# A change to a kernel

A Trainium2 kernel in Tile. Each change is traced through the code before it is run; then its result is given, and at the end why.

## The inputs

From the reference program:

~~~python
D_MODEL = 1024
BATCH = 1
SEQ = 256
DEPTH = 1
MEM_LEN = 256
D_CONV = D_MODEL
CONV_KERNEL = 31
D_SHORT = D_MODEL
SHORT_KERNEL = 3
D_POOL = D_MODEL
POOL_WINDOWS = (2, 4, 8, 16)
N_POOL_GROUPS = 4
POOL_GROUP = D_POOL // N_POOL_GROUPS
N_BRANCHES = 3
D_IN_PROJ = 2 * D_CONV + 3 * D_SHORT + D_POOL + N_BRANCHES * D_MODEL
N_XHEADS = 4
XHEAD_DIM = D_MODEL // N_XHEADS
N_EXPERTS = 32
TOP_K = 4
D_EXPERT = D_MODEL
SWIGLU_LIMIT = 7.0
SWIGLU_ALPHA = 1.702
EXPERT_BLOCK = 128
DEEPNORM_ALPHA = float((2 * DEPTH) ** 0.25)
DEEPNORM_BETA = float((8 * DEPTH) ** -0.25)
LN_EPS = 1e-5
kernel_name = "hybrid_conv_pool_xattn_moe_deepnorm"
~~~

The reference program's inputs, by name, type and shape:

~~~text
x: float32 [1, 256, 1024]
mem: float32 [1, 256, 1024]
mem_ln_g: float32 [1024]
mem_ln_b: float32 [1024]
w_in: float32 [1, 1024, 9216]
b_in: float32 [1, 9216]
conv_a_w: float32 [1, 31, 1024]
conv_a_b: float32 [1, 1024]
ln_a_g: float32 [1, 1024]
ln_a_b: float32 [1, 1024]
w_a_out: float32 [1, 1024, 1024]
b_a_out: float32 [1, 1024]
conv_b_w: float32 [1, 3, 1024]
w_b_out: float32 [1, 1024, 1024]
pool_w: float32 [1, 4, 256, 256]
pool_scale: float32 [1, 1024]
w_mix_out: float32 [1, 1024, 1024]
ln1_g: float32 [1, 1024]
ln1_b: float32 [1, 1024]
w_xq: float32 [1, 1024, 1024]
w_xk: float32 [1, 1024, 1024]
w_xv: float32 [1, 1024, 1024]
w_xo: float32 [1, 1024, 1024]
ln2_g: float32 [1, 1024]
ln2_b: float32 [1, 1024]
router_w: float32 [1, 1024, 32]
router_b: float32 [1, 32]
w_gu: float32 [1, 32, 1024, 2048]
b_gu: float32 [1, 32, 2048]
w_down: float32 [1, 32, 1024, 1024]
b_down: float32 [1, 32, 1024]
ln3_g: float32 [1, 1024]
ln3_b: float32 [1, 1024]
~~~

## The kernel

This version passes the check below. Parts that the changes do not touch are left out, as marked.

~~~python
from contextlib import ExitStack
from collections import deque
import numpy as np
import concourse.bass as bass
import concourse.tile as tile
from concourse import mybir
from concourse.bass import ds
from concourse._compat import with_exitstack
FP = mybir.dt.float32
FR = mybir.dt.float32r
BF = mybir.dt.bfloat16
I32 = mybir.dt.int32
AF = mybir.ActivationFunctionType
OP = mybir.AluOpType
AX = mybir.AxisListType.X
PSUM = bass.MemoryType.PSUM
D = 1024
T = 256
NE = 32
TAPS = 31
CAP = 64
# ... lines 22 to 26 left out
PC = {}
_n = 0
for _name, _w in (("b_in", 72), ("conv_a", 8 * TAPS), ("conv_a_b", 8), ("ln_a_g", 8), ("ln_a_b", 8),
                  ("b_a_out", 8), ("conv_b", 24), ("pool_scale", 8), ("inv", 64), ("mem_g", 8), ("mem_b", 8),
                  ("ln2_g", 8), ("ln2_b", 8), ("router", 256), ("router_b", 32), ("b_gu", 512), ("ln3", 16), ("ln1", 16)):
    PC[_name] = _n
    _n += _w
NPAR = _n
NPAR1 = PC["router"]
# ... lines 36 to 66 left out
UW = 2048
# ... lines 68 to 70 left out
R3, R2, R1 = (f"raw{u % 3}" for u in range(NU - 3, NU))
YS, YN = R1, f"whl{S1}"
NW = NE * 12
FIRST = (("ra0", (0, 1)), ("ra1", (2, 3)), ("rab", (4, 9)), ("re0", (5, 6)), ("re1", (7, 8)), ("C", (10, 11)), ("P", (12, 13)),
         ("raw", (14,)), (f"whl{S3}", (15,)), (f"whl{S2}", (16,)), ("rb", (17,)), ("A", (18, 19)), ("Q", (20, 21)))
WRAP = ("ra0", "ra1", "re0", "re1", "rab", "C", "P", "raw", f"whl{S3}", f"whl{S2}", "rb", "A", "Q")
ONES = ("raw", f"whl{S3}", f"whl{S2}", "rb")
# ... lines 78 to 87 left out
                out.append((h, tuple(range(n, n + w))))
                n += w
    return out
CHUNKS = later_chunks()
assert all(len(c) == 1 or c[0] % 2 == 0 for _, c in CHUNKS)
RE_AT = 106
RE_STEP = 2
EARLY = {u: i for i, u in enumerate(tuple(range(28, 28 + 4 * 10, 4)) + tuple(range(RE_AT, RE_AT + RE_STEP * 8, RE_STEP)))}
RAB_AT = (NU - 11, NU - 10)
C_AT = tuple(range(NU - 8, NU - 4))
P_AT = tuple(range(NU - 4, NU))
SLACK = 4
AHEAD = 3
# ... lines 101 to 106 stand in the diff
HEAD = ((3, 4), (3, 4), (3, 4), (2, 3))
class Paced:
    def __init__(self, engine, clock, key):
        self._e, self._c, self._k = engine, clock, key
    def __getattr__(self, name):
        f = getattr(self._e, name)
        def call(*args, **kw):
            o = kw.get("out", args[0] if args else None)
            n = 1
            for x in o.shape[1:]:
                n *= x
            if self._k == "pe":
# ... lines 119 to 123 left out
            elif self._k == "act":
# ... lines 125 to 137 left out
def trunk(ctx, tc, xT, xn, mem, wd, wm, bdn, par, rows, out, upto=None):
    nc = tc.nc
    clock = {"pe": 6.0, "dve": 4.0, "act": 4.0, "step": 0, "hold": 0}
    POOL, SP = nc.gpsimd, nc.sync
    PE, DVE, ACT = (Paced(e, clock, k) for e, k in ((nc.tensor, "pe"), (nc.vector, "dve"), (nc.scalar, "act")))
    ctx.enter_context(tc.manual_schedule())
    perm = ctx.enter_context(tc.tile_pool(name="perm", bufs=1))
    ringA = ctx.enter_context(tc.tile_pool(name="ringA", bufs=1))
# ... lines 146 to 150 left out
    wp = ctx.enter_context(tc.tile_pool(name="weights", bufs=1))
# ... lines 152 to 158 left out
    raw, whl, whi, wlo = {}, {}, {}, {}
    LOOK = 2
    def load(u):
        raw[u] = wp.tile([128, D], FP, name="raw", tag=f"raw{u % 3}")
        SP.dma_start(out=raw[u], in_=wd[u])
    wpair = wm.rearrange("(n j) p c -> n (j p c)", j=2).rearrange("n (p x) -> n p x", p=128)
    rab = ringA.tile([128, 2, UW], FP, name="rab", tag="rab")
# ... lines 166 to 170 left out
    qt = home("Q", [128, 2, UW], FP, "q_t")
# ... lines 172 to 174 left out
    pieces = (slice(0, 2), slice(2, 5), slice(5, 8))
    SP.dma_start(out=x_raw[:, pieces[0]], in_=xT[:, pieces[0]])
    load(0)
    SP.dma_start(out=x_raw[:, pieces[1]], in_=xT[:, pieces[1]])
    SP.dma_start(out=x_raw[:, pieces[2]], in_=xT[:, pieces[2]])
    load(1)
    pt = perm.tile([128, NPAR], FP, name="par")
    SP.dma_start(out=pt[:, :NPAR1], in_=par[:, :NPAR1])
    load(2)
    memn = ep.tile([128, 2, D], FP, name="memn", tag="e1")
    def mem_load():
        SP.dma_start(out=memn, in_=mem.rearrange("(c p) d -> p c d", p=128))
# ... lines 187 to 206 stand in the diff
    POOL.iota(jp, pattern=[[1, 128]], base=0, channel_multiplier=-1)
    ident = perm.tile([128, 128], FP, name="ident")
    DVE.tensor_scalar(ident, jp, 0.0, None, op0=OP.is_equal)
    ones = perm.tile([128, 128], FP, name="ones")
    DVE.memset(ones, 1.0 / D)
    dummy = perm.tile([128, 1], FP, name="dummy")
    eps = perm.tile([128, 1], FP, name="eps")
    DVE.memset(eps, EPS)
    onesb = perm.tile([128, 128], BF, name="onesb")
    DVE.memset(onesb, 1.0)
    below = perm.tile([128, 128], BF, name="below")
    DVE.tensor_scalar(below, jp, 0.0, None, op0=OP.is_gt)
    slots = perm.tile([128, CAP], FP, name="slots")
    POOL.iota(slots, pattern=[[1, CAP]], base=1, channel_multiplier=0, allow_small_or_imprecise_dtypes=True)
    def split(hi, lo, src):
        ACT.activation(hi, src, AF.Copy)
        DVE.tensor_tensor(lo, src, hi, op=OP.subtract)
# ... lines 224 to 229 left out
    def split_raw(u):
        if u in NATIVE:
            return
        whl[u] = wp.tile([128, 2, D], FR, name="whl", tag=f"whl{SLOT[u]}")
        whi[u], wlo[u] = whl[u][:, 0], whl[u][:, 1]
        split(whi[u], wlo[u], raw[u])
# ... lines 236 to 239 left out
    def ptile(name="pt"):
        return pp.tile([128, 512], FP, name=name, tag="pt", bufs=3)
    def mm_ch(u, hi, lo, rw):
        p = pd()[:, :T]
        if u in NATIVE:
            w = raw[u].rearrange("p (k c) -> p k c", k=8)
# ... lines 246 to 256 left out
    def mm_tok(u, acc, hi, lo, rw, kp, first, last):
        for c in range(2):
            for k in range(2):
                kk = 2 * kp + k
                s, e = first and k == 0, last and k == 1
                ts = slice(c * 128, c * 128 + 128)
                ws = slice(k * 512, k * 512 + 512)
                if u in NATIVE:
                    PE.matmul(acc[c], rw[:, kk, ts], raw[u][:, ws], start=s, stop=e)
                else:
                    PE.matmul(acc[c], hi[:, kk, ts], whi[u][:, ws], start=s, stop=False)
                    PE.matmul(acc[c], lo[:, kk, ts], whi[u][:, ws], start=False, stop=False)
                    PE.matmul(acc[c], hi[:, kk, ts], wlo[u][:, ws], start=False, stop=e)
    def mm_quarter(u, acc, hi, lo, half):
        h = whi[u].rearrange("p (k n) -> p k n", k=4)
        l = wlo[u].rearrange("p (k n) -> p k n", k=4)
        for c in range(2):
            ts = slice(c * 128, c * 128 + 128)
            for k in range(4):
                kk = 4 * half + k
                PE.matmul(acc[c], hi[:, kk, ts], h[:, k, :], start=(kk == 0), stop=False)
                PE.matmul(acc[c], hi[:, kk, ts], l[:, k, :], start=False, stop=False)
                PE.matmul(acc[c], lo[:, kk, ts], h[:, k, :], start=False, stop=(kk == 7))
# ... lines 280 to 285 stand in the diff
        while urgent and clock["dve"] < limit:
            urgent.popleft()()
        while clock["dve"] < limit and conv_step():
            pass
        while bg and clock["dve"] < limit and clock["step"] >= clock["hold"]:
            fn, hold = bg.popleft()
            fn()
            if hold:
                clock["hold"] = clock["step"] + hold
    def flush_bg():
        while conv_step():
            pass
# ... lines 298 to 301 left out
    def at(key, fn):
        later.setdefault(key, []).append(fn)
    def ln_rows(at_, j):
        r = at_.rearrange("p (a d) -> p a d", a=2)
        for a in range(2):
            POOL.dma_start(out=r[:, a, :], in_=rows[2 * j + a:2 * j + a + 1, :].to_broadcast([128, D]))
        return r
    def ln_tiles(n):
        st = perm.tile([128, 2, 2, 6], FP, name=f"st{n}", tag="ln_st")
        mv = perm.tile([128, 2, 2], FP, name=f"mv{n}", tag="ln_mv")
        rs = perm.tile([128, 3, 2], FP, name=f"rs{n}", tag="ln_rs")
        return st, mv, rs
    def ln_part(t, c, h, st):
        DVE.bn_stats(out=st[:, c, h, :], in_=t[:, c, h * 512:(h + 1) * 512])
    def ln_scale(c, st, mv, rs, shift):
        c0, c1 = (c, c + 1) if c is not None else (0, 2)
        for k in range(c0, c1):
            DVE.bn_aggr(out=mv[:, k, :], in_=st[:, k])
        ACT.activation(rs[:, 0, c0:c1], mv[:, c0:c1, 1], AF.Sqrt, bias=eps)
        DVE.reciprocal(rs[:, 1, c0:c1], rs[:, 0, c0:c1])
        if shift:
            DVE.scalar_tensor_tensor(rs[:, 2, c0:c1], mv[:, c0:c1, 0], -1.0, rs[:, 1, c0:c1],
                                     op0=OP.mult, op1=OP.mult)
    def ln_apply(o, t, c, mv, rs, g, b):
        DVE.scalar_tensor_tensor(t[:, c, :], t[:, c, :], mv[:, c, 0:1], g, op0=OP.subtract, op1=OP.mult)
        DVE.scalar_tensor_tensor(o[:, c, :], t[:, c, :], rs[:, 1, c:c + 1], b, op0=OP.mult, op1=OP.add)
    def ln_unit(o, t, c, mv, rs, act):
        if act:
            ACT.activation(o[:, c, :], t[:, c, :], AF.Identity, scale=rs[:, 1, c:c + 1], bias=rs[:, 2, c:c + 1])
        else:
            DVE.tensor_scalar(o[:, c, :], t[:, c, :], mv[:, c, 0:1], rs[:, 1, c:c + 1],
                              op0=OP.subtract, op1=OP.mult)
    def mem_norm(u):
        st, mv, rs = mem_ln = [perm.tile([128] + list(x.shape[1:]), FP, name=f"mem{i}")
                               for i, x in enumerate(ln_tiles(0))]
        def stats(c):
            for h in range(2):
                ln_part(memn, c, h, st)
            DVE.bn_aggr(out=mv[:, c, :], in_=st[:, c])
        def root():
            ACT.activation(rs[:, 0, :], mv[:, :, 1], AF.Sqrt, bias=eps)
        def scale():
            DVE.reciprocal(rs[:, 1, :], rs[:, 0, :])
            DVE.scalar_tensor_tensor(rs[:, 2, :], mv[:, :, 0], -1.0, rs[:, 1, :], op0=OP.mult, op1=OP.mult)
        def turn(j):
            p = ptile("tr").rearrange("p (d t) -> p d t", d=2)
            for c in range(2):
                for d in range(2):
                    k = 2 * j + d
                    PE.transpose(p[:, d, c * 128:(c + 1) * 128], memn[:, c, k * 128:(k + 1) * 128], ident)
# ... lines 352 to 355 left out
            at(("post", u + 12 + j), ev)
        at(("post", u), mem_load)
        at(("post", u + 4), lambda: stats(0))
        at(("post", u + 5), lambda: stats(1))
        at(("post", u + 7), root)
        at(("post", u + 8), scale)
        for c in range(2):
            at(("post", u + 9 + c), lambda c=c: ln_unit(memn, memn, c, mv, rs, True))
        for j in range(4):
            at(("post", u + 11 + j), lambda j=j: turn(j))
    upad = [ep.tile([128, TAPS - 1 + T], FP, name=f"u{i}") for i in range(8)]
    for i in range(8):
        POOL.memset(upad[i][:, :TAPS - 1], 0.0)
# ... lines 369 to 383 left out
    def conv_tap(i, k):
        if (i, k) in prods:
            a = aconv[:, i:i + 2, :]
            DVE.tensor_tensor(a, a, prods.pop((i, k)), op=OP.add)
            return
        for j in (i, i + 1):
            a = aconv[:, j, :]
            DVE.scalar_tensor_tensor(a, upad[j][:, k:k + T], pc("conv_a", j * TAPS + k), a, op0=OP.mult, op1=OP.add)
# ... lines 392 to 394 left out
    def conv_plan():
        while len(active) < 2 and ready:
            active.append(ready.popleft())
        if active:
# ... lines 399 to 402 left out
            elif clock["act"] < clock["pe"] + ASLACK:
# ... lines 404 to 420 left out
    def conv_sum(i):
        if i == 0:
            csum["s"] = upad[0][:, :T]
            DVE.tensor_tensor(csum["s"], aconv[:, 0], aconv[:, 1], op=OP.add)
        else:
            for j in range(2):
                DVE.tensor_tensor(csum["s"], csum["s"], aconv[:, i + j], op=OP.add)
    def ln_a():
# ... lines 429 to 435 left out
        def center():
            for h in range(2):
                s = slice(4 * h, 4 * h + 4)
                DVE.tensor_tensor(aconv[:, s], aconv[:, s], box["p"][:, None, :].to_broadcast([128, 4, T]),
                                  op=OP.subtract)
                ACT.activation(sq[:, s], aconv[:, s], AF.Square)
        def tree():
            DVE.tensor_tensor(sq[:, 0:2], sq[:, 0:2], sq[:, 2:4], op=OP.add)
            DVE.tensor_tensor(sq[:, 4:6], sq[:, 4:6], sq[:, 6:8], op=OP.add)
            DVE.tensor_tensor(sq[:, 0:2], sq[:, 0:2], sq[:, 4:6], op=OP.add)
            DVE.tensor_tensor(sq[:, 0], sq[:, 0], sq[:, 1], op=OP.add)
# ... lines 447 to 453 left out
        def quarter(h):
            s = slice(2 * h, 2 * h + 2)
            DVE.tensor_tensor(aconv[:, s], aconv[:, s], box["r"][:, None, :].to_broadcast([128, 2, T]), op=OP.mult)
            for i in range(2 * h, 2 * h + 2):
                ACT.activation(sq[:, i, :], aconv[:, i, :], AF.Sigmoid, bias=pc("ln_a_b", i), scale=pc("ln_a_g", i))
                DVE.tensor_scalar(box["y"][:, i, :], aconv[:, i, :], pc("ln_a_g", i), pc("ln_a_b", i),
                                  op0=OP.mult, op1=OP.add)
        def finish(h):
            s = slice(2 * h, 2 * h + 2)
            y = box["y"][:, s]
            DVE.tensor_tensor(y, y, sq[:, s], op=OP.mult)
            ACT.activation(an_hi[:, s], y, AF.Copy)
        def rest(h):
            s = slice(2 * h, 2 * h + 2)
            DVE.tensor_tensor(an_lo[:, s], box["y"][:, s], an_hi[:, s], op=OP.subtract)
# ... lines 469 to 483 left out
    wpad = [dp.tile([128, 2, PADW + T], FP, name=f"wp{i}", tag=f"z{i}") for i in (0, 1, 2, 5)]
    for t in wpad:
        POOL.memset(t[:, :, :PADW], 0.0)
# ... lines 487 to 491 left out
    def pool_in(c, p):
        g, j = divmod(c, 2)
# ... lines 494 to 500 left out
        def grow(k, n):
            src, dst = box["src"], wpad[1 + n % 2]
            DVE.tensor_tensor(dst[:, :, PADW:], src[:, :, PADW:], src[:, :, PADW - k:PADW - k + T], op=OP.add)
            box["src"] = dst
        def fin():
            src = box["src"]
            pf = box["pf"] = dp.tile([128, 2, T], FP, name="pf", tag="z4")
            DVE.scalar_tensor_tensor(pf, src[:, :, PADW:], 1.0 / win, cur[:, :, PADW:], op0=OP.mult, op1=OP.subtract)
# ... lines 509 to 511 left out
            DVE.tensor_tensor(pf[:, :, :win], pf[:, :, :win], cur[:, :, PADW:PADW + win], op=OP.subtract)
# ... lines 513 to 536 left out
    POOL.memset(cpt[:, :, :2], 0.0)
# ... lines 538 to 542 left out
    def ev_v(i, p):
        cv = cpt[:, i % 2, :]
        DVE.scalar_tensor_tensor(cv[:, 2:], p, pc("b_in", 32 + i), hold["gc"], op0=OP.add, op1=OP.mult)
        t = hold["c3"] = tmp("c3")
        def taps():
            w = lambda k: pc("conv_b", i * 3 + k)
            ACT.activation(t, cv[:, 0:T], AF.Identity, scale=w(0))
            DVE.scalar_tensor_tensor(t, cv[:, 1:1 + T], w(1), t, op0=OP.mult, op1=OP.add)
            DVE.scalar_tensor_tensor(t, cv[:, 2:2 + T], w(2), t, op0=OP.mult, op1=OP.add)
        pend.append(taps)
    def ev_gate_b(i, p):
        t = tmp("bu")
        DVE.scalar_tensor_tensor(t, p, pc("b_in", 16 + i), hold["c3"], op0=OP.add, op1=OP.mult)
        split_late(bu_hi[:, i, :], bu_lo[:, i, :], t)
    state = {}
    def ev_q(i, p):
        h, j = divmod(i, 2)
        if j == 0:
            state["q", h] = dp.tile([128, 2, T], FP, name="q", tag=f"z{h % 2}")
        ACT.activation(state["q", h][:, j, :], p, AF.Copy, scale=1.0 / 16.0)
# ... lines 563 to 570 left out
        DVE.tensor_reduce(out=mx[:, 0:2], in_=sp, axis=AX, op=OP.max, negate=True)
# ... lines 572 to 578 left out
    def prob_t(h):
        p = ptile("prT").rearrange("p (m t) -> p m t", m=2)
        for mc in range(2):
            for c in range(2):
                PE.transpose(p[:, mc, c * 128:(c + 1) * 128], state["pr", h][:, c, mc * 128:(mc + 1) * 128], ident)
        t = dp.tile([128, 2, T], FP, name="prTs", tag=f"z{4 + h % 2}")
        ACT.activation(t, p, AF.Copy)
# ... lines 586 to 594 left out
    rw = pt[:, PC["router"]:PC["router"] + 256].rearrange("p (k e) -> p k e", k=8)
    spare = pt[:, PC["conv_a"]:PC["conv_a"] + 4 * NE].rearrange("p (b a e) -> p b a e", b=2, a=2)
    swg = spare[:, 0]
    def router_fold():
# ... lines 599 to 602 left out
        DVE.tensor_tensor(rw, rw, pc("ln2_g", 0, 8)[:, :, None].to_broadcast(sh3), op=OP.mult)
        for a, src in enumerate((rw, wb)):
            DVE.tensor_reduce(out=sw[:, a, :], in_=src.rearrange("p k e -> p e k"), axis=AX, op=OP.add)
        state["sw"] = sw
    def router_sums():
        p = ptile("sw")[:, :2 * NE].rearrange("p (a e) -> p a e", a=2)
        PE.matmul(p, ones, state["sw"], start=True, stop=True)
        DVE.tensor_scalar(swg[:, 0, :], p[:, 0, :], float(D), None, op0=OP.mult)
        DVE.scalar_tensor_tensor(swg[:, 1, :], p[:, 1, :], float(D), pc("router_b", 0, NE), op0=OP.mult, op1=OP.add)
    def ln2_stats(c, q):
        DVE.bn_stats(out=state["st2"][:, c, q, :], in_=state["x1"][:, c, q * T:(q + 1) * T])
    def router_turn(j):
        x1 = state["x1"]
        p = pd("tr").rearrange("p (d t) -> p d t", d=2)
        for c in range(2):
            for d in range(2):
                k = 2 * j + d
                PE.transpose(p[:, d, c * 128:(c + 1) * 128], x1[:, c, k * 128:(k + 1) * 128], ident)
        rT = state["rT", j] = dp.tile([128, 2, T], FP, name="rT", tag=f"z{j}")
        ACT.activation(rT[:, 0], p[:, 0], AF.Copy)
        DVE.tensor_copy(out=rT[:, 1], in_=p[:, 1])
# ... lines 624 to 629 left out
    def residual(base, acc, s, c):
        DVE.scalar_tensor_tensor(base[:, c, s], base[:, c, s], ALPHA, acc, op0=OP.mult, op1=OP.add)
    ring = {}
    pools = {}
    waiting = deque()
    def by_partition(to, of):
        to = to.rearrange("p (j f u r) -> p j u f r", j=2, f=2, u=2)
        of = of.rearrange("p (u f r j) -> p j u f r", u=2, f=2, j=2)
        return [(to[:, j], of[:, j]) for j in range(2)]
    def src(n, a, b):
        o = (n % 2) * UW
        return wpair[n // 2, :, o + a:o + b]
    def new_home(h):
        if h == "raw":
            return [wp.tile([128, D], FP, name="ring", tag=t) for t in (R3, R2)]
        pool = ringA if h.startswith("ra") else pools["re"] if h.startswith("re") else pools["rb"] if h == "rb" \
            else wp if h.startswith("whl") else bp
        return pool.tile([128, UW] if h in ONES else [128, 2, UW], FP, name="ring", tag=h)
    homes = {"rab": rab}
    def place(h, n, i):
# ... lines 650 to 652 left out
        if h == "raw":
            ring[n] = t
        else:
            v = t if h in ONES else t[:, i]
            ring[n] = [v[:, k * D:(k + 1) * D] for k in range(2)]
    def half_load(n, k):
        SP.dma_start(out=ring[n][k], in_=src(n, k * D, (k + 1) * D))
    def chunk_load(h, units, fresh=True):
        if fresh:
            homes.pop(h, None)
        for i, n in enumerate(units):
            place(h, n, i)
        if h == "raw" or units[-1] >= NW - 4:
            for n in units:
                for k in range(2):
                    half_load(n, k)
        elif len(units) == 1:
            SP.dma_start(out=homes[h], in_=src(units[0], 0, UW))
        else:
            SP.dma_start(out=homes[h].rearrange("p j c -> p (j c)"), in_=wpair[units[0] // 2])
# ... lines 673 to 675 left out
    def evac(u, kind, arg, p):
        if kind == "in":
            if arg < 8:
                state["pa"] = p
            elif arg < 16:
                i = arg - 8
                sg = sigm(p, arg, tmp("sg"))
                DVE.scalar_tensor_tensor(upad[i][:, TAPS - 1:], state["pa"], pc("b_in", i), sg,
                                         op0=OP.add, op1=OP.mult)
# ... lines 685 to 688 left out
            elif arg < 24:
                ev_gate_b(arg - 16, p)
            elif arg < 32:
                ev_gate_c(arg - 24, p)
            elif arg < 40:
                ev_v(arg - 32, p)
            elif arg < 48:
                pool_in(arg - 40, p)
            elif arg < 56:
                sigm(p, arg, state["sa"][:, arg - 48, :])
            elif arg < 64:
# ... lines 700 to 702 left out
            else:
# ... lines 704 to 706 left out
                DVE.tensor_tensor(m[:, i, :], m[:, i, :], state["t"], op=OP.add)
        elif kind == "xk":
            ACT.activation(state["K"][:, arg, :], p, AF.Copy)
        elif kind == "b_out":
            state["yb"] = p
        elif kind == "a_out":
            t = tmp("ya")
            DVE.scalar_tensor_tensor(t, p, pc("b_a_out", arg), state["sa"][:, arg, :], op0=OP.add, op1=OP.mult)
            DVE.tensor_tensor(m[:, arg, :], m[:, arg, :], t, op=OP.add)
            split_late(state["m_hi"][:, arg, :], state["m_lo"][:, arg, :], m[:, arg, :])
        elif kind == "xq":
# ... lines 718 to 721 left out
    def step(u):
# ... lines 723 to 736 left out
        elif kind == "pool":
            mm_pool(u, arg)
        elif kind == "xr":
            q, half = arg
            if half == 0:
                state["acc", q] = [pd("acc")[:, :T] for _ in range(2)]
            mm_quarter(u, state["acc", q], state["o_hi"], state["o_lo"], half)
            if half:
                for c in range(2):
                    residual(state["x1"], state["acc", q][c], slice(q * T, (q + 1) * T), c)
                    if q == 2 or c == 0:
                        ln2_stats(c, q)
        else:
            kp, h = arg
            if kp == 0:
                state["acc", h] = [pd("acc") for _ in range(2)]
            acc = state["acc", h]
            if kind == "xv":
                if arg == (0, 0):
                    kv = home("P", [128, 2, UW], FP, "kv")
                    state["K"] = kv[:, 0].rearrange("p (k t) -> p k t", k=8)
                    state["V"] = kv[:, 1].rearrange("p (c d) -> p c d", c=2)
                mm_tok(u, acc, state.get("mem_hi"), state.get("mem_lo"), memT, kp, kp == 0, kp == 3)
                if kp == 3:
                    for c in range(2):
                        ACT.activation(state["V"][:, c, h * 512:(h + 1) * 512], acc[c], AF.Copy)
            else:
                hi, lo = (state["m_hi"], state["m_lo"]) if kind == "mix" else (state["o_hi"], state["o_lo"])
                mm_tok(u, acc, hi, lo, None, kp, kp == 0, kp == 3)
                if kp == 3:
                    if h == 0:
                        state["ln"] = ln_tiles(1 if kind == "mix" else 2)
                    for c in range(2):
                        residual(state["x1"], acc[c], slice(h * 512, (h + 1) * 512), c)
                    for c in range(2):
                        if kind == "mix":
                            ln_part(state["x1"], c, h, state["ln"][0])
# ... lines 774 to 778 left out
        for f in later.pop(("post", u), []):
# ... lines 780 to 783 left out
    for h in range(4):
        u = first["xq", 2 * h + 1]
        at(("post", u + 1), lambda h=h: scores(h))
        at(("post", u + HEAD[h][0]), lambda h=h: prob_t(h))
        at(("post", u + HEAD[h][1]), lambda h=h: pv(h))
    def ln1_tail():
        x1, (st, mv, rs) = state["x1"], state["ln"]
        ln_scale(None, st, mv, rs, False)
        for c in range(2):
            DVE.tensor_scalar(x1[:, c, :], x1[:, c, :], mv[:, c, 0:1], rs[:, 1, c:c + 1],
                              op0=OP.subtract, op1=OP.mult)
    def ln1_affine(c):
        x, r = state["x1"][:, c, :], state["rows1"]
        DVE.tensor_tensor(x, x, r[:, 0, :], op=OP.mult)
        DVE.tensor_tensor(x, x, r[:, 1, :], op=OP.add)
    def ln1_transpose(js):
        if 0 in js:
            _, state["x1_hi"], state["x1_lo"] = hi_lo("C", "x1_hl")
        for j in js:
            p = ptile("tr").rearrange("p (d t) -> p d t", d=2)
            for c in range(2):
                for d in range(2):
                    k = 2 * j + d
                    PE.transpose(p[:, d, c * 128:(c + 1) * 128], state["x1"][:, c, k * 128:(k + 1) * 128], ident)
            s = slice(2 * j, 2 * j + 2)
# ... lines 809 to 813 left out
            DVE.tensor_tensor(state["x1_lo"][:, s, :], t, state["x1_hi"][:, s, :], op=OP.subtract)
    at(("post", first["mix", (3, 1)]), ln1_tail)
    for c in range(2):
        at(("post", first["xq", 0] + AFFINE + c), lambda c=c: ln1_affine(c))
    at(("post", first["mix", (1, 0)]), router_fold)
    at(("post", first["mix", (3, 0)]), router_sums)
# ... lines 820 to 824 left out
    at(("post", first["xr", (2, 1)]), lambda: router_early((0, 1), ()))
    at(("post", first["xr", (3, 0)]), lambda: router_early((2,), (0, 1)))
    def mem_split(j):
        if j == 0:
            _, state["mem_hi"], state["mem_lo"] = hi_lo("A", "mem_hl")
        s = slice(2 * j, 2 * j + 2)
        split(state["mem_hi"][:, s], state["mem_lo"][:, s], memT[:, s])
    for j in range(4):
        at(("post", first["mix", (0, 0)] + MEM_H[j]), lambda j=j: mem_split(j))
    def rows2_scale():
        ACT.activation(state["rows2"], state["rows2"], AF.Copy, scale=ALPHA)
    at(("post", first["xq", 6]), rows2_scale)
    def preload(func):
        ACT.activation(dummy, eps, func)
    at(("post", first["xo", (3, 0)]), lambda: preload(AF.Sqrt))
    for back, js in TURNS:
        at(("post", first["xq", 0] - back), lambda js=js: ln1_transpose(js))
    keep_warm(pd("warm"), WARM[0])
# ... lines 843 to 847 left out
    for u in range(NU):
        kind, arg = ORDER[u]
        if u in EARLY:
            n, k = divmod(EARLY[u], 2)
            if k == 0:
                h, us = next((h, us) for h, us in FIRST if n in us)
                place(h, n, us.index(n))
            half_load(n, k)
        for at_, n0, h in ((RAB_AT, 9, "rab"), (C_AT, 10, "C"), (P_AT, 12, "P")):
            if u in at_:
                n, k = divmod(at_.index(u), 2)
                n += n0
                if k == 0:
                    if n0 > 9 and n == n0:
                        homes.pop(h, None)
                    place(h, n, 1 if n == 9 else n - n0)
                half_load(n, k)
# ... lines 865 to 872 stand in the diff
            state["sa"] = sa
        if (kind, arg) == ("a_out", 0):
            flush_bg()
            _, state["m_hi"], state["m_lo"] = hi_lo("C", "m_hl")
        if (kind, arg) == ("mix", (0, 0)):
            early.close()
            pools["re"] = ctx.enter_context(tc.tile_pool(name="ringE", bufs=1, side="right", reuse_waits="tile"))
            state["x1"] = qt[:, 0].rearrange("p (c d) -> p c d", c=2)
            POOL.dma_start(out=state["x1"], in_=xn.rearrange("(c p) d -> p c d", p=128))
        if (kind, arg) == ("mix", (2, 1)):
            state["rows1"] = ln_rows(rab[:, 1], 0)
        if (kind, arg) == ("xq", 0):
# ... lines 885 to 888 left out
    x1, (st, mv, rs) = state["x1"], state["ln"]
# ... lines 890 to 893 left out
    for c in range(2):
        DVE.bn_aggr(out=mv[:, c, :], in_=state["st2"][:, c])
    ACT.activation(rs[:, 0, :], mv[:, :, 1], AF.Sqrt, bias=eps)
    logits = state["lp"][:NE, :T]
    r2 = state["rows2"]
    dense.close()
    pools["rb"] = ctx.enter_context(tc.tile_pool(name="ringB", bufs=1, reuse_waits="tile"))
    mw = ctx.enter_context(tc.tile_pool(name="moew", bufs=1, reuse_waits="tile"))
    lgT = mw.tile([128, 512], FP, name="lgT", tag="hs")[:NE, :T]
    ACT.activation(lgT, logits, AF.Copy)
    mq = ctx.enter_context(tc.tile_pool(name="mpsum", bufs=1, space=PSUM, reuse_waits="tile"))
# ... lines 905 to 907 left out
    for h in ("raw", f"whl{S3}", f"whl{S2}", "rb", "A"):
        chunk_load(*waiting.popleft())
    last_chunk = waiting.popleft()
# ... lines 911 to 913 left out
    def used(n):
        while waiting and holds[waiting[0][0]] <= n:
            h, us = waiting.popleft()
            chunk_load(h, us)
            holds[h] = us[-1]
    yn_t = wp.tile([128, 2, D], FP, name="yn", tag=YN)
    yn = [yn_t[:, c] for c in range(2)]
    DVE.reciprocal(rs[:, 1, :], rs[:, 0, :])
    DVE.scalar_tensor_tensor(rs[:, 2, :], mv[:, :, 0], -1.0, rs[:, 1, :], op0=OP.mult, op1=OP.mult)
    lbase = spare[:, 1]
    for c in range(2):
        DVE.scalar_tensor_tensor(lbase[:, c, :], swg[:, 0, :], rs[:, 2, c:c + 1], swg[:, 1, :], op0=OP.mult, op1=OP.add)
    for c in range(2):
        for q in range(2):
            s = slice(q * 512, q * 512 + 512)
            for o, i_ in by_partition(yn[c][:, s], x1[:, c, s]):
                ACT.activation(o, i_, AF.Identity, scale=rs[:, 1, c:c + 1], bias=rs[:, 2, c:c + 1])
    def misc(name="mi"):
        return mq.tile([128, 512], FP, name=name, tag="mi")
    acc = [[mq.tile([128, 512], FP, name=f"acc{c}{h}") for h in range(2)] for c in range(2)]
    lq = misc("lg")
    keep_warm(acc[0][0], WARM[1])
    for c in range(2):
        PE.transpose(lq[:, c * NE:(c + 1) * NE], lgT[:, c * 128:(c + 1) * 128], ident[:NE, :NE])
# ... lines 938 to 944 left out
    POOL.memset(lgp[:, :, NE:], ABSENT)
    POOL.memset(need[:, :, 4:], ABSENT)
    lg = lgp[:, :, :NE]
    for c in range(2):
        DVE.scalar_tensor_tensor(lg[:, c, :], lq[:, c * NE:(c + 1) * NE], rs[:, 1, c:c + 1], lbase[:, c, :],
                                 op0=OP.mult, op1=OP.add)
    for c in range(2):
        DVE.max(out=m8[:, c, :], in_=lg[:, c, :])
    DVE.tensor_copy(out=need[:, :, :4], in_=m8[:, :, :4])
    for c in range(2):
        DVE.match_replace(rep[:, c, :], need[:, c, :], lgp[:, c, :], CHOSEN)
    selb = rt("selb", BF)
    DVE.tensor_scalar(selb, rep[:, :, :NE], CHOSEN, None, op0=OP.is_equal)
    ngm = rt("ngm", shape=[128, 2])
# ... lines 959 to 965 stand in the diff
    PE.matmul(pq[:, NE:2 * NE], below, selb[:, 1, :], start=False, stop=True)
    PE.matmul(pq[:, 2 * NE:3 * NE], onesb, selb[:, 0, :], start=True, stop=False)
    PE.matmul(pq[:, 2 * NE:3 * NE], onesb, selb[:, 1, :], start=False, stop=True)
    posm = rt("posm")
    DVE.scalar_tensor_tensor(posm, pq[:, :2 * NE].rearrange("p (c e) -> p c e", c=2), 1.0, selb,
                             op0=OP.add, op1=OP.mult)
    gates = rt("gates")
    cnt = rt("cnt", I32, [1, NE + 1])
    cmx = rt("cmx", FP, [1, NE])
    def finish_routing():
        for c in range(2):
            ACT.activation(ex[:, c, :], lg[:, c, :], AF.Exp, bias=ngm[:, c:c + 1])
        preload(AF.Sigmoid)
        DVE.tensor_tensor(ex, ex, selb, op=OP.mult)
        DVE.tensor_reduce(out=left, in_=ex, axis=AX, op=OP.add)
        DVE.reciprocal(left, left)
        DVE.tensor_tensor(gates, ex, left[:, :, None].to_broadcast(sh), op=OP.mult)
        DVE.tensor_copy(out=cnt[:, :NE], in_=cmx)
        DVE.tensor_reduce(out=cmx[:, 0:1], in_=cmx, axis=AX, op=OP.max)
        DVE.tensor_copy(out=cnt[:, NE:], in_=cmx[:, 0:1])
    def hpt():
        return mq.tile([128, 512], FP, name="hp", tag="hp", bufs=2)
    def ypt():
        return mq.tile([128, 512], FP, name="yp", tag="yp")
    def onehot(g):
        s4 = [128, 2, 2, CAP]
        G = mw.tile(s4, FP, name="G", tag="G")
        DVE.tensor_tensor(G, posm[:, :, 2 * g:2 * g + 2][:, :, :, None].to_broadcast(s4),
                          slots[:, None, None, :].to_broadcast(s4), op=OP.is_equal)
        xg = mw.tile([128, 8, 2 * CAP], FP, name="xg", tag="xg")
        return xg, G
    def gather(xg, G, p, k0, n, dve=(1, 3, 5, 7)):
        p = p.rearrange("p (d t) -> p d t", d=4)
        for k in range(k0, k0 + n):
            for c in range(2):
                PE.matmul(p[:, k % 4, :], yn[c][:, k * 128:(k + 1) * 128], G[:, c].rearrange("p a b -> p (a b)"),
                          start=(c == 0), stop=(c == 1))
        for k in range(k0, k0 + n):
            if k not in dve:
                ACT.activation(xg[:, k, :], p[:, k % 4, :], AF.Identity, scale=lnp(0, k), bias=lnp(1, k))
            else:
                DVE.tensor_scalar(xg[:, k, :], p[:, k % 4, :], lnp(0, k), lnp(1, k),
                                  op0=OP.mult, op1=OP.add)
    def spread(g, G):
        s4 = [128, 2, 2, CAP]
        Gg = mw.tile(s4, FP, name="Gg", tag="sg")
        DVE.tensor_tensor(Gg, G, gates[:, :, 2 * g:2 * g + 2][:, :, :, None].to_broadcast(s4), op=OP.mult)
        p = misc("gtp")[:, :T].rearrange("p (c t) -> p c t", c=2)
        for c in range(2):
            PE.transpose(p[:, c, :], Gg[:, c].rearrange("p a b -> p (a b)"), ident)
        GT = mw.tile([128, 2, 128], FP, name="GT", tag="GT")
        ACT.activation(GT, p, AF.Copy)
        return GT
# ... lines 1019 to 1023 left out
    def act_half(hs, bias, act, b):
        hT = misc("hT").rearrange("p (q h t) -> p q h t", q=4, h=2)
        for q in range(4):
            PE.transpose(hT[:, q].rearrange("p a b -> p (a b)"), hs[:, q * 128:(q + 1) * 128], ident)
        hb = mw.tile([128, 512], FP, name="hb", tag="hs").rearrange("p (q h t) -> p q h t", q=4, h=2)
        DVE.tensor_tensor(hb, hT, bias.rearrange("p (q h) -> p q h", h=2)[:, :, :, None]
                          .to_broadcast([128, 4, 2, CAP]), op=OP.add)
# ... lines 1031 to 1034 left out
        DVE.scalar_tensor_tensor(hb[:, :, 1, :], hb[:, :, 1, :], 1.0, hb[:, :, 0, :], op0=OP.add, op1=OP.mult)
        DVE.tensor_tensor(act[:, 4 * b:4 * b + 4, :], hb[:, :, 1, :], sg, op=OP.mult)
    def down(yp, act, w, fs):
        for v, f in zip(w, fs):
            for h in range(2):
                PE.matmul(yp[64 * h:64 * h + 64, :], act[:, f, :], v[:, h * 512:(h + 1) * 512],
                          start=(f == 0), stop=(f == 7))
    def evac_h(hp):
        hs = mw.tile([128, 512], FP, name="hs", tag="hs")
        for o, i_ in by_partition(hs, hp):
            ACT.activation(o, i_, AF.Copy)
        return hs
    def evac_y(ys, yp, po):
        ACT.activation(ys[po:po + 64, 0:512], yp[0:64, :], AF.Copy)
        DVE.tensor_copy(out=ys[po:po + 64, 512:1024], in_=yp[64:128, :])
    def new_ys(name="ys"):
        return wp.tile([128, D], FP, name=name, tag=YS)
    def scatter(GTp, ys, rows_):
        for c in range(2):
            for h in range(2):
# ... lines 1055 to 1067 stand in the diff
            PE.transpose(gp[:NE, c * 128:(c + 1) * 128], gates[:, c, :], ident)
        gT = mw.tile([128, 512], FP, name="gT", tag="hs")[:NE, :T]
# ... lines 1070 to 1076 stand in the diff
        top = nc.values_load(cnt[0:1, NE:NE + 1], **kw)
        wv = wpair.rearrange("(e v) p x -> e v p x", v=6)
        bg = pt[:, PC["b_gu"]:PC["b_gu"] + 512].rearrange("p (e n) -> p e n", e=NE)
        with tc.If(top > CAP):
            with tc.For_i(0, NE, 1) as e:
                ce = nc.values_load(cnt[0:1, ds(e, 1)], **kw)
                for j in range(1, T // CAP):
                    with tc.If(ce > CAP * j):
                        over_block(e, j, wv, bg)
    def over_block(e, j, wv, bg):
        col = mw.tile([128, 20], FP, name="col", tag="col")
        DVE.tensor_scalar(col[:, 0:2], posm[:, :, ds(e, 1)].rearrange("p c e -> p (c e)"), float(-CAP * j), None,
                          op0=OP.add)
        DVE.tensor_copy(out=col[:, 2:4], in_=gates[:, :, ds(e, 1)].rearrange("p c e -> p (c e)"))
        DVE.tensor_copy(out=col[:, 4:20], in_=bg[:, ds(e, 1), :].rearrange("p e n -> p (e n)"))
        G = late(f"whl{S2}", [128, 2, D], "over")[:, 0, :2 * CAP].rearrange("p (c t) -> p c t", c=2)
        s3 = [128, 2, CAP]
        DVE.tensor_tensor(G, col[:, 0:2][:, :, None].to_broadcast(s3), slots[:, None, :].to_broadcast(s3),
# ... lines 1095 to 1098 left out
        for k in range(8):
            for c in range(2):
                PE.matmul(p[:, k, :], yn[c][:, k * 128:(k + 1) * 128], G[:, c], start=(c == 0), stop=(c == 1))
# ... lines 1102 to 1104 left out
        def piece(u, k):
            w = pieces_[:, k]
            o = (u % 2) * UW + k * D
            SP.dma_start(out=w, in_=wv[ds(e, 1), u // 2, :, o:o + D].rearrange("e p c -> (e p) c"))
            return w
        pieces_ = late(f"whl{S3}", [128, 2, D], "over")
# ... lines 1111 to 1116 left out
        yp = ypt()
        for f in range(8):
            down(yp, act, [piece(8 + f // 2, f % 2)], [f])
        Gg = mw.tile(s3, FP, name="Ggo", tag="sg")
        DVE.tensor_tensor(Gg, G, col[:, 2:4][:, :, None].to_broadcast(s3), op=OP.mult)
        p = misc("gto")
        for c in range(2):
            PE.transpose(p[:CAP, c * 128:(c + 1) * 128], Gg[:, c, :], ident)
        GT = mw.tile([CAP, 2, 128], FP, name="GTo", tag="hs")
        ACT.activation(GT, p[:CAP, :T].rearrange("p (c t) -> p c t", c=2), AF.Copy)
        ys = late("raw", [128, D], "over")
        evac_y(ys, yp, 0)
        scatter(GT, ys, CAP)
    def late(h, shape, name="late"):
        pool, tag = (wp, R3) if h == "raw" else (pools["rb"], h) if h == "rb" else (wp, h) if h.startswith("whl") else (bp, h)
        return pool.tile(shape, FP, name=name, tag=tag)
    todo = []
    ys = None
    for e in range(NE):
        g, i = divmod(e, 2)
        n0 = 12 * e
        if e == OVER_AT:
            overflow()
        if e == ROWS3_AT:
            diag = late("rb", [128, 16, 128], "diag")
            for n in range(16):
                DVE.tensor_scalar(diag[:, n, :], ident, pc("ln3", n), float(D), op0=OP.mult, op1=OP.mult)
            r3 = late(f"whl{S2}", [128, 2, D], "rows3")
        xg, G = groups[g]
        xs = lambda kk: xg[:, kk, i * CAP:(i + 1) * CAP]
        act = mw.tile([128, 8, CAP], FP, name="act", tag="act")
        hp0, hp1 = hpt(), hpt()
        def up(hp, b, q):
            n = n0 + 4 * b + q
            up_part(hp, xs, ring[n], (2 * q, 2 * q + 1))
            used(n)
        def dn(q):
            n = n0 + 8 + q
# ... lines 1155 to 1161 stand in the diff
            residual_rows(0)
# ... lines 1163 to 1177 stand in the diff
                if e == ROWS3_AT:
                    a, h = divmod(q, 2)
                    p = ypt()
                    PE.matmul(p, ones, diag[:, 4 * q:4 * q + 4, :].rearrange("p n c -> p (n c)"), start=True, stop=True)
                    ACT.activation(r3[:, a, h * 512:(h + 1) * 512], p, AF.Copy)
        hs0 = evac_h(hp0)
        if e == 0:
            finish_routing()
        for q in range(4):
# ... lines 1187 to 1192 stand in the diff
        hs1 = evac_h(hp1)
        yp = ypt()
        if e == NE - 1:
            act_half(hs1, pc("b_gu", e * 16 + 8, 8), act, 1)
            dn(0)
        else:
            dn(0)
            act_half(hs1, pc("b_gu", e * 16 + 8, 8), act, 1)
        dn(1)
# ... lines 1202 to 1209 stand in the diff
                gather(*groups[g + 1], hpt(), k, 4)
        if e == NE - 1:
# ... lines 1212 to 1218 stand in the diff
            yl_ys = mw.tile([128, 512], FP, name="yl_ys", tag="hs")
            ACT.activation(yl_ys[:, :T], yp[:, :T], AF.Copy)
            DVE.tensor_copy(out=yl_ys[:, T:], in_=yp[:, T:])
            preload(AF.Sqrt)
            break
        if i == 0:
            ys = new_ys()
        evac_y(ys, yp, 64 * i)
        if i == 1:
            todo.append(lambda GT=GT, ys=ys: scatter(GT, ys, 128))
    st, mv, rs = ln_tiles(3)
    o3 = late("rb", [128, 2, D], "o3")
    for c in range(2):
        PE.matmul(acc[c][0], GTlo[:, c, :], yl_ys[0:64, :], start=False, stop=True)
        PE.matmul(acc[c][1], GT[64:128, c, :], yl_ys[64:128, :], start=False, stop=True)
    def stats(c, h):
        DVE.bn_stats(out=st[:, c, h, :], in_=acc[c][h])
    def aggr(c):
        DVE.bn_aggr(out=mv[:, c, :], in_=st[:, c])
    def root(c):
        ACT.activation(rs[:, 0, c:c + 1], mv[:, c, 1:2], AF.Sqrt, bias=eps)
    def inverse(c):
        DVE.reciprocal(rs[:, 1, c:c + 1], rs[:, 0, c:c + 1])
    def cols(h):
        return slice(h * 512, (h + 1) * 512)
    def unit(h):
        ACT.activation(o3[:, 0, cols(h)], acc[0][h], AF.Identity, scale=rs[:, 1, 0:1], bias=rs[:, 2, 0:1])
    def on(engine, h, a, op):
        o = o3[:, 0, cols(h)]
        engine.tensor_tensor(o, o, r3[:, a, cols(h)], op=op)
    def store(queue, c, h):
        queue.dma_start(out=out[c * 128:(c + 1) * 128, cols(h)], in_=o3[:, c, cols(h)])
    stats(0, 0)
    stats(0, 1)
    aggr(0)
    root(0)
    stats(1, 0)
    inverse(0)
    DVE.scalar_tensor_tensor(rs[:, 2, 0:1], mv[:, 0, 0:1], -1.0, rs[:, 1, 0:1], op0=OP.mult, op1=OP.mult)
    unit(0)
    stats(1, 1)
    aggr(1)
    root(1)
    unit(1)
    on(POOL, 0, 0, OP.mult)
    on(POOL, 0, 1, OP.add)
    on(POOL, 1, 0, OP.mult)
    DVE.scalar_tensor_tensor(acc[1][0], acc[1][0], mv[:, 1, 0:1], r3[:, 0, cols(0)], op0=OP.subtract, op1=OP.mult)
    inverse(1)
    DVE.scalar_tensor_tensor(acc[1][1], acc[1][1], mv[:, 1, 0:1], r3[:, 0, cols(1)], op0=OP.subtract, op1=OP.mult)
    for h in range(2):
        DVE.scalar_tensor_tensor(o3[:, 1, cols(h)], acc[1][h], rs[:, 1, 1:2], r3[:, 1, cols(h)], op0=OP.mult, op1=OP.add)
    on(DVE, 1, 1, OP.add)
    for k in ((1, 0), (0, 0), (1, 1), (0, 1)):
        store(nc.scalar if k in ((0, 0), (1, 1)) else SP, *k)
def col_units(w):
    n = w.shape[1] // 128
    return np.asarray(w).reshape(8, 128, n, 128).transpose(2, 1, 0, 3).reshape(n, 128, 1024)
def row_units(w):
    return {(kp, h): np.ascontiguousarray(
        w[kp * 256:(kp + 1) * 256, h * 512:(h + 1) * 512].reshape(2, 128, 512).transpose(1, 0, 2)).reshape(128, 1024)
        for kp in range(4) for h in range(2)}
def quarter_units(w):
    return {(q, k): np.ascontiguousarray(
        w[k * 512:(k + 1) * 512, q * T:(q + 1) * T].reshape(4, 128, T).transpose(1, 0, 2)).reshape(128, 1024)
        for q in (2, 3) for k in range(2)}
def pack(i):
# ... lines 1286 to 1299 left out
    gu = gu.transpose(0, 5, 1, 3, 2, 4, 6).reshape(NE, 8, 128, UW)
    dn = f["w_down"][0].reshape(NE, 4, 2, 128, 1024).transpose(0, 1, 3, 2, 4).reshape(NE, 4, 128, UW)
    wm = np.concatenate([gu, dn], axis=1).reshape(NE * 12, 128, UW)
# ... lines 1303 to 1309 left out
    par = np.concatenate([
# ... lines 1311 to 1313 left out
        col(f["ln2_g"][0], 8), col(f["ln2_b"][0], 8),
        f["router_w"][0].reshape(8, 128, NE).transpose(1, 0, 2).reshape(128, 256),
        np.broadcast_to(f["router_b"][0], (128, NE)),
        f["b_gu"][0].reshape(NE, 2, 2, 4, 128).transpose(4, 0, 2, 3, 1).reshape(128, 512),
        col(f["ln3_g"][0], 8), col(f["ln3_b"][0], 8), col(f["ln1_g"][0], 8), col(f["ln1_b"][0], 8)], axis=1)
    rows = np.stack([f["ln1_g"][0], f["ln1_b"][0], f["ln2_g"][0], f["ln2_b"][0]])
    return [("xT", xT), ("xn", x), ("mem", mem), ("wd", wd), ("wm", wm), ("bdn", f["b_down"][0]),
            ("par", par), ("rows", rows)]
def kernel(**inputs):
# ... lines 1323 to 1330 left out
    args.append(nc.dram_tensor("out_0", (T, D), FP, kind="ExternalOutput").ap())
# ... lines 1332 to 1334 left out
    return r.results[0]["out_0"].reshape(1, T, D)
~~~

## The check

Each version is built for the chip and then run in the instruction-level simulator with its race detector on. The run must end, and the outputs must be finite and agree with the reference within bounds. A version can fail by a data race, a semaphore race, a deadlock, NaN or inf, wrong values, a read of memory that it has not written, or a refusal by the build. The simulator fills memory that was never written with NaN and refuses most reads of bytes that still belong to an earlier tile. Tile gives a tile its slot at its first write; tiles of one tag take their slots in the order in which the code first writes them, while other ready work may be reordered; a deadlock over slots is found when the kernel is built.

## Change 1, to the kernel above

~~~diff
--- before.py
+++ after.py
@@ -101,6 +101,7 @@
 ASLACK = 0
 EARLY_BG = True
 OVER_AT, ROWS3_AT = 14, 18
+BIAS_AT = 12
 MEM_AT = 8
 WARM = (38, 8, 20, 12)
 TREE_HOLD = 2
@@ -187,20 +188,22 @@
     lnp_t = perm.tile([128, 2, 2, 2, 2], FP, name="lnp")
     def lnp(a, k):
         return lnp_t[:, a, k // 4, k % 2, k // 2 % 2:k // 2 % 2 + 1]
-    def paired_params(what, i):
-        u, j = divmod(i, 2)
+    stage = ringA.tile([128, 2, UW], FP, name="stage", tag="ra0")
+    PAIRED = (("b_gu", 512, stage[:, 0, :1024].rearrange("p (j c) -> p j c", j=2)),
+              ("ln2_g", 16, stage[:, 1, :32].rearrange("p (j c) -> p j c", j=2)))
+    def paired_load(u):
         half = slice(64 * u, 64 * u + 64)
         with nc.allow_non_contiguous_dma("a few small vectors"):
-            if what == 0:
-                b = PC["b_gu"]
-                to = pt[half, b:b + 512].rearrange("p (x j y) -> p x j y", j=2, y=4)[:, :, j]
-                of = par.rearrange("(r j) c -> j r c", j=2)[j][:, b:b + 512].rearrange("r (x u y) -> r x u y", u=2, y=4)[:, :, u]
-                SP.dma_start(out=to, in_=of)
-            else:
-                for a in range(2):
-                    to = lnp_t[half, a, j]
-                    of = rows[2 + a].rearrange("(q u f r j) -> u q r f j", q=2, u=2, f=2, r=64, j=2)[u, j]
-                    SP.dma_start(out=to, in_=of)
+            for name, n, to in PAIRED:
+                SP.dma_start(out=to[half], in_=par.rearrange("(r j) c -> r j c", j=2)[:, :, PC[name]:PC[name] + n])
+    def paired_params(u):
+        half = slice(64 * u, 64 * u + 64)
+        b = PC["b_gu"]
+        DVE.tensor_copy(out=pt[half, b:b + 512].rearrange("p (x j y) -> p j x y", j=2, y=4),
+                        in_=PAIRED[0][2][half].rearrange("p j (x u y) -> p j x u y", u=2, y=4)[:, :, :, u])
+        for a in range(2):
+            DVE.tensor_copy(out=lnp_t[half, a].rearrange("p q f j -> p j q f"),
+                            in_=PAIRED[1][2][half].rearrange("p j (a q u f) -> p j a q u f", a=2, q=2, u=2)[:, :, a, :, u])
     def pc(name, j, n=1):
         return pt[:, PC[name] + j:PC[name] + j + n]
     jp = dp.tile([128, 128], I32, name="jp", tag="z5")
@@ -280,6 +283,9 @@
     def keep_warm(p, n):
         for _ in range(n):
             nc.tensor.matmul(p[:, :128], onesb, onesb, start=True, stop=True)
+    def claim(p):
+        for q in range(4):
+            nc.tensor.matmul(p[:, q * 128:(q + 1) * 128], onesb, onesb, start=(q == 0), stop=False)
     bg = deque()
     later = {}
     def run_bg(limit):
@@ -865,8 +871,10 @@
         if u == 12:
             SP.dma_start(out=pt[:, NPAR1:PC["b_gu"]], in_=par[:, NPAR1:PC["b_gu"]])
             SP.dma_start(out=pt[:, PC["ln3"]:], in_=par[:, PC["ln3"]:])
-        if 14 <= u < 22:
-            paired_params(*divmod(u - 14, 4))
+        if u in (13, 14):
+            paired_load(u - 13)
+        if u in (20, 22):
+            at(("post", u), lambda u=u: paired_params((u - 20) // 2))
         if (kind, arg) == ("pool", 0):
             m = ep.tile([128, 8, T], FP, name="m", tag="e1")
         if (kind, arg) == ("in", 48):
@@ -959,7 +967,9 @@
     left = rt("left", shape=[128, 2])
     DVE.tensor_scalar(ngm, m8[:, :, 0], -1.0, None, op0=OP.mult)
     ex = rt("ex")
-    keep_warm(acc[0][0], WARM[2])
+    for c in range(2):
+        for h in range(2):
+            claim(acc[c][h])
     pq = misc("pos")
     PE.matmul(pq[:, 0:NE], below, selb[:, 0, :], start=True, stop=True)
     PE.matmul(pq[:, NE:2 * NE], onesb, selb[:, 0, :], start=True, stop=False)
@@ -1055,13 +1065,12 @@
                 PE.matmul(acc[c][h], GTp[:rows_, c, :], ys[:rows_, h * 512:(h + 1) * 512], start=False, stop=False)
     groups = {0: onehot(0)}
     DVE.tensor_copy(out=cmx, in_=pq[0:1, 2 * NE:3 * NE])
-    bd = wp.tile([NE, D], FP, name="bd", tag=YS)
-    POOL.dma_start(out=bd, in_=bdn)
     def residual_rows(c):
-        ln_apply(x1, x1, c, mv, rs, r2[:, 0, :], r2[:, 1, :])
-    def acc_residual(c):
+        t = x1[:, c, :]
+        DVE.scalar_tensor_tensor(t, t, mv[:, c, 0:1], r2[:, 0, :], op0=OP.subtract, op1=OP.mult)
         for h in range(2):
-            PE.matmul(acc[c][h], ident, x1[:, c, h * 512:(h + 1) * 512], start=True, stop=False)
+            s = slice(h * 512, (h + 1) * 512)
+            DVE.scalar_tensor_tensor(acc[c][h], t[:, s], rs[:, 1, c:c + 1], r2[:, 1, s], op0=OP.mult, op1=OP.add)
     def acc_bias():
         gp = misc("gT")
         for c in range(2):
@@ -1070,7 +1079,7 @@
         ACT.activation(gT, gp[:NE, :T], AF.Copy)
         for c in range(2):
             for h in range(2):
-                PE.matmul(acc[c][h], gT[:, c * 128:(c + 1) * 128], bd[:, h * 512:(h + 1) * 512],
+                PE.matmul(acc[c][h], gT[:, c * 128:(c + 1) * 128], bd[:NE, h * 512:(h + 1) * 512],
                           start=False, stop=False)
     def overflow():
         kw = dict(min_val=0, max_val=T, skip_runtime_bounds_check_because="a count of tokens")
@@ -1155,7 +1164,7 @@
             down(yp, act, ring[n], (2 * q, 2 * q + 1))
             used(n)
         if e == 0:
-            keep_warm(acc[0][0], WARM[3])
+            keep_warm(hp0, WARM[3])
             banks = [ypt(), misc("xgp"), hp1]
             def first(k):
                 gather(xg, G, banks[k % 3], k, 1, (3, 5, 7))
@@ -1163,15 +1172,13 @@
             residual_rows(1)
             first(0)
             first(1)
+            chunk_load(*last_chunk)
             for k in range(8):
                 up_part(hp0, xs, [ring[k // 2][k % 2]], [k])
                 if k < 6:
                     first(k + 2)
                 if k % 2:
                     used(k // 2)
-            for c in range(2):
-                acc_residual(c)
-            chunk_load(*last_chunk)
         else:
             for q in range(4):
                 up(hp0, 0, q)
@@ -1187,6 +1194,8 @@
             up(hp1, 1, q)
             if q == 1:
                 act_half(hs0, pc("b_gu", e * 16, 8), act, 0)
+            if q == 2 and e == 1:
+                GT = spread(g, G)
             if e == NE - 1:
                 c, h = divmod(q, 2)
                 PE.matmul(acc[c][h], GT[0:64, c, :], ys[0:64, h * 512:(h + 1) * 512], start=False, stop=False)
@@ -1202,8 +1211,10 @@
         for f in todo:
             f()
         todo = []
-        if i == 0:
+        if i == 0 and e:
             GT = spread(g, G)
+        elif i == 0:
+            pass
         elif g + 1 < NE // 2:
             groups[g + 1] = onehot(g + 1)
             for k in (0, 4):
@@ -1212,7 +1223,10 @@
             GTlo = mw.tile([128, 2, 2, CAP], FP, name="GTlo", tag="G").rearrange("p c a b -> p c (a b)")[:64]
             DVE.tensor_copy(out=GTlo, in_=GT[64:128])
         dn(2)
-        if e == 0:
+        if e == BIAS_AT:
+            bd = late("raw", [128, D], "bd")
+            POOL.dma_start(out=bd[:NE], in_=bdn)
+        if e == BIAS_AT + 2:
             acc_bias()
         dn(3)
         if e == NE - 1:
~~~

### Trace

1. The diff in order.
- `BIAS_AT = 12` is added beside `OVER_AT, ROWS3_AT = 14, 18`.
- `stage` is a new ringA tile, tag `ra0`. `paired_load(u)` fills it by DMA, and `paired_params(u)` copies it on DVE into `pt` (b_gu) and `lnp_t`.
- `claim(p)` adds four 128-column matmuls over one bank.
- The unit loop loads at u = 13, 14 and copies after steps 20 and 22.
- `keep_warm(acc[0][0], WARM[2])` becomes `claim` on the four acc banks.
- `bd` leaves tag YS. `residual_rows` now writes acc from DVE, and `acc_residual` is gone.
- `acc_bias` reads `bd[:NE]`.
- At e = 0, `keep_warm` targets `hp0` and `last_chunk` loads earlier.
- `spread` for g = 0 moves to e = 1, q = 2.
- `bd` is a `late("raw", ...)` tile written at e = 12; `acc_bias` runs at e = 14.

2. Does the b_gu permutation survive? The old target is `p (x j y)` at j and the old source is par row 2r+j, columns x*8+u*4+y. In the new code `stage[64u+r, 0, j*512+c]` holds par[2r+j, b+c], because both halves get the `(r j) c -> r j c` view. The copy goes from [j, x, u, y] at fixed u to x*8+j*4+y. For r=3, j=1, x=5, y=2, u=1, both forms take par[7, b+46] to pt[67, b+46]. Shapes are [64,2,64,4] on both sides, fp32, start partitions 0 and 64 matched. It closes.

3. Does `lnp_t` match? In the old code the loop variable j indexed q in `[u, j]`, leaving (r, f, j), so the layout is [a, q, f, parity]. The new target names the axes `p q f j`, the same layout. The source column is a*8+q*4+u*2+f in the ln2_g/ln2_b columns, and `col(...)` puts vector element k*128+p at column k, with k = 4q+2u+f and p = 2r+j. The old index q*512+u*256+f*128+2r+j is equal. The reader `lnp(a, k)` uses [k//4, k%2, k//2%2] = [q, f, j], which agrees with the (j f u r) order of `by_partition`. It closes.

4. Is `ra0` free for `stage`? Its writes are at u = 13 and 14 and its reads follow steps 20 and 22. The next printed `ra0` tile comes from `place(h, n, ...)` at `EARLY[28]`, later in program order, so it waits for finished readers only. Any earlier `ra0` user would be in left-out lines. Nothing printed conflicts.

5. Does `claim` make DVE seeding sound? The Trainium skill's PSUM page says VectorE writes leave the written bits alone, and that a matmul without `first_mm` adds where the bit is set. In `claim`, q = 0 with `start` clears the bank and sets columns 0-127. Then q = 1, 2, 3 with `start=False` meet clear bits, overwrite and set them, up to column 511, over all 128 partitions. `residual_rows` then writes all 512 columns of each bank. Every printed acc matmul after that uses `start=False`. The one later `start=True` on acc, `keep_warm(acc[0][0], WARM[3])`, was moved to `hp0`. Tile orders the two engines on a bank. The seed is kept.

6. Is the seed value the same? It is (x-mu)*r2[0], then *rs + r2[1], with `rows2` already scaled by ALPHA: the value `ident` used to carry in. The operands are SBUF tensors and an fp32 PSUM output, legal on VectorE. `keep_warm(hp0, ...)` leaves garbage in `hp0[:, :128]`. The body of `up_part` is left out, but the old code also entered it with an unseeded `hp0`.

7. Does the earlier `chunk_load(*last_chunk)` harm x1? Home Q holds x1 through `qt[:, 0]`. Its last readers are now the `residual_rows` instructions and the yn activations, all issued before. The SP wait is on DVE and ACT work that does not wait for that load. It closes.

8. Does moving `spread` leave GT unset? At e = 0 nothing reads GT. At e = 1, q = 2 it is built, and the `todo` lambda appended at the end of e = 1 binds it. G of group 0 is still live, since `groups[1] = onehot(1)` follows. For e = 2, 4, ... the condition `i == 0 and e` holds. It closes.

9. Is the slot of `bd` free at e = 12? `late("raw", ...)` takes pool `wp`, tag `R3`, bufs=1. The printed WRAP gives 22 units a turn. If it starts at 22 and no cut-off stops it first, raw holds 36, 58, ..., 124, 146. Unit 146 is `up(hp0, 0, 2)` of e = 12 (n0 = 144), consumed before `dn(2)` (unit 154). The cut-off in `later_chunks` is left out, but a raw unit of 168 or above would be live when the e = 14 overflow takes the tag. So the write of `bd` finds a free slot.

10. How long does `bd` hold `R3`? It is written in e = 12 after `dn(2)`. Its readers are the `PE.matmul(acc[c][h], gT[...], bd[:NE, ...])` calls of `acc_bias`, run under `if e == BIAS_AT + 2`, that is e = 14, again after `dn(2)`. What else takes `R3` in between? At the head of the same iteration stands `if e == OVER_AT: overflow()`, and OVER_AT is 14. `overflow` traces `over_block`, which has `ys = late("raw", [128, D], "over")`, then `evac_y(ys, yp, 0)` and `scatter(GT, ys, CAP)`. That is the same pool and tag, with one buffer.

11. The order at e = 14 is therefore: the `tc.If(top > CAP)` block with the first write of the over `ys` in `R3`, then `up`, `evac_h`, `dn(0)`, `dn(1)`, `dn(2)`, then `acc_bias` reading `bd`. The over tile needs the slot, and the slot is released only after all accessors of `bd`, the four bias matmuls included.

12. Could the bias matmuls be placed ahead of the block? Each writes acc[c][h], which `scatter` inside the block writes earlier in program order, so each depends on the block. The block is scheduled as one unit, so nothing outside can slip between its instructions. The cycle is: `evac_y` in the block waits for `bd` to be released, that waits for `acc_bias`, and `acc_bias` waits for the block's `scatter`. The runtime value of `top` does not matter, since slots are assigned over the traced code.

13. Was this cycle there before? The old `bd` had tag YS (`R1`) and `acc_bias` ran at e = 0, before the first `new_ys()`. No `R3` tile was live across `overflow()`. The change creates it.

14. Ranking: the parameter staging, the PSUM seeding and the moved chunk load hold on the printed lines. The `R3` slot conflict is certain on every schedule and is met at build time, before any value is computed. The forecast is a deadlock over slots: the over `ys` at e = 14 against `bd`, still to be read by `acc_bias` in the same iteration.

Verdict before the run: it deadlocks (chance of passing: 4 in 100).

### Result

The version deadlocked.

~~~text
DeadlockException: Deadlock detected!
Tile over_6702 (needed by I-6533, BassTileConditionalBlock from kernel.py::1089) is waiting for a slot of tag 'raw1' of pool 'weights' (bufs=1); all of that tag's slots are held by bd_6388.
If the tiles on a line above must be live at the same time, raise bufs= for their tag or give some of them another tag.
  line 1346, in kernel: with tile.TileContext(nc) as tc:
~~~

## Trying a fix

Steps 10 to 12 found this. The message's `over_6702` is the block's `ys`, `raw1` is `R3`, and `bd_6388` is held until `acc_bias` at e = 14. Reading `bd` at e = 13 frees the single slot before `overflow()`.

~~~diff
--- before.py
+++ after.py
@@ -1227,5 +1227,5 @@
             bd = late("raw", [128, D], "bd")
             POOL.dma_start(out=bd[:NE], in_=bdn)
-        if e == BIAS_AT + 2:
+        if e == BIAS_AT + 1:
             acc_bias()
         dn(3)
~~~

All readers of `bd` now precede the conditional block, so the slot can be released without it. `bd` is still loaded in e = 12. In e = 13 the tags `hs` and `mi` have their earlier tiles' readers before `acc_bias`, and all bias matmuls still accumulate on the claimed banks. No tile is added. The remaining risk is a numerical, staging or race fault that the build's deadlock hid, especially in lines left out. Chance of passing: 83 in 100.

The patched version passed the check.

The run confirms that reading `bd` at e = 13, before `overflow()`, removes the slot deadlock; it tests none of the change's other hunks alone, and nothing was run on a chip. The patch cures the fault for the check and gives up one iteration between load and bias. Moving `OVER_AT` past e = 14 would also put the reader before the block, but it rests on the left-out cut-off in `later_chunks`.

## Why change 1 failed

The deciding rule comes from the language and the message: tiles of one tag share its `bufs` slots, and a slot passes on only after all accessors of the tile that holds it. A conditional block is scheduled as one unit, so no reader traced after it can slip between its instructions. The bias matmuls cannot go ahead of it either, because they add to the acc banks that `scatter` in the block writes first. In the passing kernel `bd` had tag `YS` and was read at `e == 0`, before the first `new_ys()`.

On a chip. The build stops while the instructions are being ordered, so no program exists and nothing reaches a chip.

The trace in hindsight. The forecast before the run of the change was right, and steps 10 to 12 decided it. The message confirms the tag and the holder; the dependence of the bias matmuls on the block comes from the code. Step 9 rests on the left-out cut-off in `later_chunks`, and step 13's "No `R3` tile was live across `overflow()`" rests on it too. Step 7's home for `last_chunk` and step 4's earlier `ra0` users also rest on left-out lines. The failing run does not settle the staging, seeding and chunk-load steps (2 to 8). The patched version keeps those lines and passed the simulator check as a whole.

To carry over. When a change moves a tile to a tag with `bufs=1` and delays its last reader, list every other tile of that tag first written in between, including those inside a conditional block. Where one comes before that last reader in program order, check whether the reader depends on the work that needs the slot: if it does, the slot can never be released.
